# A change to a kernel

A Trainium2 kernel in Tile for eight cores. Each change is traced through the code before it is run; then its result is given, and at the end why.

## The inputs

From the reference program:

~~~python
D_MODEL = 1024
BATCH = 1
SEQ = 512
DEPTH = 1
N_MEM = 256
MEM_HEADS = 4
MEM_HEAD_DIM = 128
MEM_WIDTH = MEM_HEADS * MEM_HEAD_DIM
D_RNN = 3 * D_MODEL // 4
LRU_BLOCK = 64
N_LRU_BLOCKS = D_RNN // LRU_BLOCK
CONV_WIDTH = 4
LRU_C = 8.0
DIL_GROUPS = ((128, 1), (512, 4), (2048, 16))
N_DIL_GROUPS = len(DIL_GROUPS)
HEADS_PER_GROUP = 4
DIL_HEAD_DIM = 64
N_DIL_HEADS = N_DIL_GROUPS * HEADS_PER_GROUP
DIL_QKV_WIDTH = 3 * N_DIL_HEADS * DIL_HEAD_DIM
DIL_OUT_WIDTH = HEADS_PER_GROUP * DIL_HEAD_DIM
NUM_BUCKETS = 32
MAX_DISTANCE = 2048
N_BRANCHES = 3
D_FF = 4 * D_MODEL
EPS = 1e-6
NEG = -1e30
SPLITS = (D_RNN, 2 * D_RNN, 2 * D_RNN + DIL_QKV_WIDTH, 2 * D_RNN + DIL_QKV_WIDTH + MEM_WIDTH)
D_IN = 2 * D_RNN + DIL_QKV_WIDTH + MEM_WIDTH + N_BRANCHES * D_MODEL
kernel_name = "hybrid_rglru_dilated_attn_memxattn_block"
_drawn_inputs = setup_float32
def setup_float32(seed: int = 0) -> dict:
    key = jax.random.key(0)
    ks = jax.random.split(key, 24)
    f32 = jnp.float32
    def nrm(k, shape, fan_in):
        return jax.random.normal(k, shape, f32) * (fan_in ** -0.5)
    def gain(k, n):
        return 1.0 + 0.05 * jax.random.normal(k, (n,), f32)
    u = jax.random.uniform(ks[11], (D_RNN,), f32, 0.9, 0.999)
    sig = u ** (1.0 / LRU_C)
    lam = jnp.log(sig) - jnp.log1p(-sig)
    return {
        "x": jax.random.normal(ks[0], (BATCH, SEQ, D_MODEL), f32),
        "mem": jax.random.normal(ks[1], (BATCH, N_MEM, D_MODEL), f32),
        "g_mix": gain(ks[2], D_MODEL),
        "w_in": nrm(ks[3], (D_MODEL, D_IN), D_MODEL),
        "b_gate": 0.01 * jax.random.normal(ks[4], (N_BRANCHES * D_MODEL,), f32),
        "conv_w": nrm(ks[5], (CONV_WIDTH, D_RNN), CONV_WIDTH),
        "conv_b": 0.01 * jax.random.normal(ks[6], (D_RNN,), f32),
        "w_rg_a": nrm(ks[7], (N_LRU_BLOCKS, LRU_BLOCK, LRU_BLOCK), LRU_BLOCK),
        "b_rg_a": 0.01 * jax.random.normal(ks[8], (D_RNN,), f32),
        "w_rg_x": nrm(ks[9], (N_LRU_BLOCKS, LRU_BLOCK, LRU_BLOCK), LRU_BLOCK),
        "b_rg_x": 0.01 * jax.random.normal(ks[10], (D_RNN,), f32),
        "lru_lambda": lam,
        "w_lru_out": nrm(ks[12], (D_RNN, D_MODEL), D_RNN),
        "rel_bias": 0.1 * jax.random.normal(ks[13], (NUM_BUCKETS, N_DIL_HEADS), f32),
        "w_dil_out": nrm(ks[14], (DIL_OUT_WIDTH, D_MODEL), DIL_OUT_WIDTH),
        "g_mem": gain(ks[15], D_MODEL),
        "w_mem_kv": nrm(ks[16], (D_MODEL, 2 * MEM_WIDTH), D_MODEL),
        "w_mem_out": nrm(ks[17], (MEM_WIDTH, D_MODEL), MEM_WIDTH),
        "w_out": nrm(ks[18], (D_MODEL, D_MODEL), D_MODEL),
        "g_mlp": gain(ks[19], D_MODEL),
        "w_mlp_in": nrm(ks[20], (D_MODEL, D_FF), D_MODEL),
        "w_mlp_out": nrm(ks[21], (D_FF, D_MODEL), D_FF),
        "g_final": gain(ks[22], D_MODEL),
    }
def setup_float32(seed=0):
    import zlib
    import numpy as np
    out = dict(_drawn_inputs(seed))
    spreads = {}
    factors = {'g_mix': 2.949,
     'b_gate': 23.781,
     'conv_b': 3.254,
     'b_rg_a': 64.0,
     'b_rg_x': 57.903,
     'rel_bias': 6.605,
     'g_mem': 8.0,
     'g_mlp': 4.768}
    for name, (base, spread) in spreads.items():
        noise = np.random.default_rng([zlib.crc32(name.encode()), seed]).standard_normal(out[name].shape)
        drawn = base * np.exp(spread * noise) if base else spread * noise
        out[name] = __import__('jax').numpy.asarray(drawn.astype(out[name].dtype))
    for name, factor in factors.items():
        out[name] = (out[name] * factor).astype(out[name].dtype)
    return out
def setup_inputs():
    return {k: jnp.asarray(v).astype(jnp.bfloat16) for k, v in setup_float32(0).items()}
~~~

## The kernel

This version passes the check below.

~~~python
import math
import numpy as np
from contextlib import ExitStack
from concourse import mybir
import concourse.bass as bass
AF = mybir.ActivationFunctionType
ALU = mybir.AluOpType
AX = mybir.AxisListType
BF = mybir.dt.bfloat16
F32 = mybir.dt.float32
EPS = 1e-6
NEG = -1e30
def input_shard_spec():
    c8 = ("core_a", "core_b", "hbm")
    return {
        "w_lru_out": (None, c8),
        "w_dil_out": (None, c8),
        "w_mem_out": (None, c8),
        "w_out": (None, c8),
        "w_mlp_in": (None, c8),
        "w_mlp_out": (c8, None),
    }
def _bucket(d):
    d = np.asarray(d)
    df = np.maximum(d, 1).astype(np.float32)
    large = 16 + (np.log(df / np.float32(16)) / np.float32(math.log(128.0)) * np.float32(16)).astype(np.int32)
    large = np.minimum(large, 31)
    return np.where(d < 16, d, large)
def _strips():
    n = np.arange(256)
    m = 127 - n
    oh = np.zeros((33, 9 * 256), np.float32)
    for idx in range(9):
        if idx < 7:
            off = 4 * m + (3 - idx)
            ok = (off >= 0) & (off <= 128)
            b = _bucket(np.maximum(off, 0))
        else:
            ok = m >= 0
            if idx == 8:
                ok = ok & (m % 4 == 0)
            b = _bucket(np.maximum(m, 0) * 4)
        row = np.where(ok, b, 32)
        oh[row, idx * 256 + n] = 1.0
    return oh
def _bf16(a):
    import ml_dtypes
    return np.ascontiguousarray(a).astype(ml_dtypes.bfloat16)
def kernel(tc, ins, outs):
    nc = tc.nc
    out = outs[0]
    G = [list(range(8))]
    with ExitStack() as es:
        P = es.enter_context(tc.sbuf_pool(name="sb", bufs=1))
        W2 = es.enter_context(tc.sbuf_pool(name="wk", bufs=2))
        PS = es.enter_context(tc.psum_pool(name="ps", bufs=1))
        DR = es.enter_context(tc.tile_pool(name="dr", bufs=1, space=bass.MemoryType.DRAM))
        def T(shape, dt, name, tag=None):
            return P.tile(shape, dt, name=name, tag=tag or name)
        def MM(shape=(128, 512), dt=F32, name="mm"):
            return PS.tile(list(shape), dt, name=name, tag="mm", bufs=4)
        memall = T([128, 8, 256], BF, "memall")
        dilall = T([64, 8, 256], BF, "dilall")
        uall = [T([96, 8, 256], BF, f"uall{i}") for i in range(2)]
        mgall = [T([128, 8, 256], BF, f"mgall{i}") for i in range(2)]
        x2all = [T([128, 8, 256], BF, f"x2all{i}") for i in range(2)]
        rs = [T([128, 1024], BF, f"rs{i}") for i in range(3)]
        rs3 = [T([128, 512], BF, f"rs3{i}") for i in range(2)]
        fin = [T([128, 8, 256], BF, f"fin{i}") for i in range(2)]
        S, A, Q = nc.sync, nc.scalar, nc.gpsimd
        ET = mybir.EngineType
        es.enter_context(tc.manual_schedule(engines={ET.SP, ET.Activation, ET.PE, ET.DVE, ET.Pool}))
        x = ins["x"]
        xs = T([128, 4, 1024], BF, "xs")
        xv = x[0].rearrange("(i r) d -> i r d", r=4)
        tab = T([33, 12], BF, "tab")
        oh_d = nc.inline_tensor(_bf16(_strips()), name="onehot_strips")
        oh = T([33, 9 * 256], BF, "oh")
        V = T([8, 128], BF, "V")
        V2 = T([19, 128], BF, "V2")
        VR = T([8, 768], BF, "VR")
        nc.vector.memset(tab[:], NEG)
        for r in range(4):
            S.dma_start(out=xs[:, r, :], in_=xv[:, r, :])
        A.dma_start(out=tab[0:32, :], in_=ins["rel_bias"][:, :])
        A.dma_start(out=V[:, :], in_=ins["g_mix"].rearrange("(k p) -> k p", p=128))
        A.dma_start(out=VR[0:4, :], in_=ins["conv_w"][:, :])
        ident = T([128, 128], BF, "ident")
        Q.memset(ident[:], 1.0)
        Q.affine_select(ident[:], ident[:], pattern=[[-1, 128]], base=0, channel_multiplier=1,
                        compare_op=ALU.is_equal, fill=0.0)
        for j, nm in enumerate(("conv_b", "b_rg_a", "b_rg_x", "lru_lambda")):
            Q.dma_start(out=VR[4 + j:5 + j, :], in_=ins[nm][:].unsqueeze(0))
        junk = T([128, 512], BF, "junk")
        nc.vector.memset(junk[:], 0.0)
        pid = S.partition_id()
        h, odd, m_ = pid // 2, pid % 2, pid // 2
        pidp = nc.tensor.partition_id()
        hp, halfp = pidp // 2, pidp % 2
        pidv = nc.vector.partition_id()
        halfv, mv_ = pidv % 2, pidv // 2
        pida = A.partition_id()
        pidq = Q.partition_id()
        mq, oddq = pidq // 2, pidq % 2
        def warm(n, rhs, name):
            pw = MM(name="pw" + name)
            w = rhs.shape[-1]
            for _ in range(n):
                nc.tensor.matmul(pw[:, 0:w], lhsT=junk[:, 0:128], rhs=rhs, start=True, stop=True)
        warm(3, junk[:], "0")
        onesf = T([128, 128], F32, "onesf")
        nc.vector.memset(onesf[:], 1.0)
        wrg = []
        for nm in ("w_rg_a", "w_rg_x"):
            t = T([128, 96], BF, nm + "_s")
            nc.vector.memset(t[:], 0.0)
            wrg.append(t)
        xl = T([128, 515], BF, "xl")
        nc.vector.memset(xl[:, 0:3], 0.0)
        mhalf = T([128, 4], F32, "mhalf")
        nc.vector.memset(mhalf[:], -0.5)
        J = T([128, 128], BF, "J")
        Q.memset(J[:], 1.0)
        Q.affine_select(J[:], J[:], pattern=[[1, 128]], base=-127, channel_multiplier=1,
                        compare_op=ALU.is_equal, fill=0.0)
        wf = ins["w_rg_a"].rearrange("n a b -> (n a) b")
        Q.dma_start(out=wrg[0][0:64, 0:64], in_=wf[bass.ds((mq * 3 + oddq * 2) * 64, 64), :])
        Q.dma_start(out=wrg[0][64:96, 64:96], in_=wf[bass.ds((mq * 3 + 1) * 64 + oddq * 32, 32), bass.ds(oddq * 32, 32)])
        Q.dma_start(out=wrg[0][96:128, 64:96], in_=wf[bass.ds((mq * 3 + 1) * 64 + 32 - oddq * 32, 32), bass.ds(oddq * 32, 32)])
        wv_ = ins["w_in"].rearrange("(k p) c -> p k c", p=128)
        fbs = m_ * 192 + odd * 128
        hos = m_ * 192 + 64 + odd * 32
        hxs = m_ * 192 + 96 - odd * 32
        wxl = T([128, 8, 128], BF, "wxl")
        S.dma_start(out=wxl[:, :, 0:64], in_=wv_[:, :, bass.ds(fbs, 64)])
        S.dma_start(out=wxl[:, :, 64:96], in_=wv_[:, :, bass.ds(hos, 32)])
        S.dma_start(out=wxl[:, :, 96:128], in_=wv_[:, :, bass.ds(hxs, 32)])
        S.dma_start(out=oh[:], in_=oh_d[:, :])
        wgl = T([128, 8, 96], BF, "wgl")
        S.dma_start(out=wgl[:, :, 0:64], in_=wv_[:, :, bass.ds(fbs + 768, 64)])
        S.dma_start(out=wgl[:, :, 64:96], in_=wv_[:, :, bass.ds(hos + 768, 32)])
        S.dma_start(out=V2[0:8, :], in_=ins["g_mem"].rearrange("(k p) -> k p", p=128))
        S.dma_start(out=V2[8:16, :], in_=ins["g_mlp"].rearrange("(k p) -> k p", p=128))
        S.dma_start(out=V2[16:19, :], in_=ins["b_gate"].rearrange("(b d) -> b d", b=3)[:, bass.ds(pid * 128, 128)])
        wqk = T([128, 8, 6, 64], BF, "wqk")
        wvv = T([128, 8, 3, 64], BF, "wvv")
        for (i, col) in ((0, 0), (1, 256), (2, 768), (3, 1024), (4, 512), (5, 1280)):
            S.dma_start(out=wqk[:, :, i, :], in_=wv_[:, :, bass.ds(h * 64 + (1536 + col), 64)])
        ms = T([128, 2, 1024], BF, "ms")
        wqm = T([128, 8, 128], BF, "wqm")
        Bt = T([128, 7, 128], BF, "Bt")
        st_sb = T([1, 7 * 256], BF, "st_sb")
        st_d = DR.tile([1, 7 * 256], BF, name="st_d")
        stx = T([128, 2, 6], F32, "stx")
        hT = T([128, 8, 4, 128], BF, "hT")
        hTf = hT[:].rearrange("p k r i -> p k (r i)")
        tpx = [MM((128, 2, 4, 128), BF, f"tpx{j}") for j in range(4)]
        def sumsq(src, col):
            ja = W2.tile([128, 512], BF, name=f"ja{col}", tag="ja")
            jb = W2.tile([128, 512], BF, name=f"jb{col}", tag="jb")
            nc.scalar.activation(ja[:], src[:, 0:512], AF.Square, accum_out=stx[:, 0, col:col + 1])
            nc.vector.scalar_tensor_tensor(jb[:], src[:, 512:1024], 1.0, src[:, 512:1024], op0=ALU.mult,
                                           op1=ALU.mult, accum_out=stx[:, 1, col:col + 1])
        rst = T([128, 6], F32, "rst")
        r32 = T([128, 6], F32, "r32")
        vtt = PS.tile([128, 16], BF, name="vt", tag="sc", bufs=2)
        vt, vt2 = vtt[:, 0:8], vtt[:, 8:16]
        for r in range(4):
            for k in range(8):
                nc.tensor.transpose(tpx[k // 2][:, k % 2, r, :], xs[:, r, k * 128:(k + 1) * 128], ident[:])
            if r == 0:
                nc.tensor.transpose(vt, V[:], ident[0:8, 0:8])
            sumsq(xs[:, r, :], r)
        vec = T([128, 8], F32, "vec")
        nc.vector.tensor_copy(vec[:], vt)
        nc.vector.scalar_tensor_tensor(rst[:, 0:4], stx[:, 0, 0:4], 1024 * EPS, stx[:, 1, 0:4], op0=ALU.add, op1=ALU.add)
        Q.tensor_tensor(rst[:, 0:4], rst[:, 0:4], mhalf[:, 0:4], op=ALU.pow)
        wf = ins["w_rg_x"].rearrange("n a b -> (n a) b")
        Q.dma_start(out=wrg[1][0:64, 0:64], in_=wf[bass.ds((mq * 3 + oddq * 2) * 64, 64), :])
        Q.dma_start(out=wrg[1][64:96, 64:96], in_=wf[bass.ds((mq * 3 + 1) * 64 + oddq * 32, 32), bass.ds(oddq * 32, 32)])
        Q.dma_start(out=wrg[1][96:128, 64:96], in_=wf[bass.ds((mq * 3 + 1) * 64 + 32 - oddq * 32, 32), bass.ds(oddq * 32, 32)])
        for k in (0, 2, 1, 3, 4, 7, 5, 6):
            dst = hT[:, k, :, :]
            src = tpx[k // 2][:, k % 2, :, :]
            if k in (0, 1, 4, 5, 6):
                nc.vector.tensor_scalar(dst, src, vec[:, k:k + 1], None, op0=ALU.mult)
            else:
                nc.scalar.activation(dst, src, AF.Copy, scale=vec[:, k:k + 1])
        nc.vector.tensor_scalar(r32[:, 0:4], rst[:, 0:4], 32.0, None, op0=ALU.mult)
        vl = T([128, 8], F32, "vl")
        rbc = T([128, 512], F32, "rbc")
        dgh = T([128, 2, 4, 128], BF, "dgh")
        onesb = T([128, 128], BF, "onesb")
        Q.memset(onesb[:], 1.0)
        for r in range(4):
            nc.vector.tensor_scalar(dgh[:, 0, r, :], ident[:], r32[:, r:r + 1], None, op0=ALU.mult)
        VW = T([8, 128], BF, "VW")
        nc.vector.tensor_copy(VW[:, 0:64], VR[:, bass.ds(mv_ * 192 + halfv * 128, 64)])
        nc.vector.tensor_copy(VW[:, 64:96], VR[:, bass.ds(mv_ * 192 + 64 + halfv * 32, 32)])
        nc.vector.tensor_copy(VW[:, 96:128], VR[:, bass.ds(mv_ * 192 + 96 - halfv * 32, 32)])
        for r in range(4):
            nc.vector.scalar_tensor_tensor(dgh[:, 1, r, :], ident[:], r32[:, r:r + 1], dgh[:, 0, r, :], op0=ALU.mult, op1=ALU.subtract)
        ps_xl = MM(name="ps_xl")
        for n, k in enumerate((0, 2, 1, 3, 4, 5, 7, 6)):
            nc.tensor.matmul(ps_xl[:], lhsT=wxl[:, k, :], rhs=hTf[:, k, :], start=n == 0, stop=n == 7)
        ob = (1 - halfp) * 512
        pb0 = PS.tile([1, 1024], F32, name="pb0", tag="sc", bufs=2)
        t0_ = tab[:, bass.ds(hp, 1)]
        nc.tensor.matmul(pb0[:, 0:512], lhsT=t0_, rhs=oh[:, bass.ds(ob, 512)], start=True, stop=True)
        nc.tensor.matmul(pb0[:, 512:1024], lhsT=t0_, rhs=oh[:, bass.ds(ob + 512, 512)], start=True, stop=True)
        nc.tensor.transpose(vt2, VW[:], ident[0:8, 0:8])
        prx = MM(name="prx")
        for j in range(2):
            nc.tensor.matmul(prx[:], lhsT=onesb[:], rhs=dgh[:, j, :, :].rearrange("p r i -> p (r i)"), start=j == 0, stop=j == 1)
        nc.scalar.copy(rbc[:], prx[:])
        nc.vector.tensor_copy(vl[:], vt2)
        sp = T([128, 4], F32, "sp")
        nc.scalar.activation(sp[:, 0:1], vl[:, 7:8], AF.Abs)
        nc.scalar.activation(sp[:, 1:2], sp[:, 0:1], AF.Exp, scale=-1.0)
        nc.scalar.activation(sp[:, 1:2], sp[:, 1:2], AF.Ln, bias=1.0)
        dum = T([1, 1], F32, "dum")
        nc.scalar.activation(dum[:], mhalf[0:1, 0:1], AF.Gelu_apprx_tanh)
        psg = MM((96, 512), F32, "ps_gl")
        for k in range(8):
            nc.tensor.matmul(psg[:], lhsT=wgl[:, k, :], rhs=hTf[:, k, :], start=k == 0, stop=k == 7)
        pb1 = PS.tile([1, 768], F32, name="pb1", tag="sc", bufs=2)
        nc.tensor.matmul(pb1[:, 0:256], lhsT=t0_, rhs=oh[:, bass.ds(ob + 1024, 256)], start=True, stop=True)
        nc.tensor.matmul(pb1[:, 256:512], lhsT=tab[:, bass.ds(hp + 4, 1)], rhs=oh[:, 1792:2048], start=True, stop=True)
        nc.tensor.matmul(pb1[:, 512:768], lhsT=tab[:, bass.ds(hp + 8, 1)], rhs=oh[:, 2048:2304], start=True, stop=True)
        cdiag = T([128, 4, 128], BF, "cdiag")
        for k in range(4):
            nc.vector.tensor_scalar(cdiag[:, k, :], ident[:], vl[:, k:k + 1], None, op0=ALU.mult)
        nc.vector.tensor_tensor(xl[:, 3:515].rearrange("p (i r) -> p r i", r=4), ps_xl[:].rearrange("p (r i) -> p r i", r=4),
                                rbc[:].rearrange("p (r i) -> p r i", r=4), op=ALU.mult)
        S.dma_start(out=ms[:], in_=ins["mem"][0].rearrange("(t p) d -> p t d", p=128))
        for g in range(3):
            S.dma_start(out=wvv[:, :, g, :], in_=wv_[:, :, bass.ds(h * 64 + (1536 + 1536 + g * 256), 64)])
        gsb = T([96, 512], BF, "gsb")
        nc.vector.tensor_tensor(gsb[:], psg[:], rbc[0:96, :], op=ALU.mult)
        nc.vector.tensor_copy(st_sb[:, 1024:1792], pb1[:])
        hb = T([128, 5], F32, "hb")
        nc.vector.tensor_scalar(hb[:, 3:5], vl[:, 5:7], 0.5, None, op0=ALU.mult)
        nc.vector.tensor_scalar(sp[:, 2:3], vl[:, 7:8], -1.0, 0.0, op0=ALU.mult, op1=ALU.max)
        c4 = T([128, 2], F32, "c4")
        nc.vector.tensor_scalar(c4[:, 0:1], sp[:, 2:3], sp[:, 1:2], 4.0, op0=ALU.add, op1=ALU.mult)
        nc.vector.tensor_scalar(c4[:, 1:2], c4[:, 0:1], -1.0, None, op0=ALU.mult)
        rbh = T([128, 256], F32, "rbh")
        nc.vector.tensor_copy(rbh[:], rbc[:, bass.ds(halfv * 256, 256)])
        rmine = T([128, 2], F32, "rmine")
        nc.vector.tensor_copy(rmine[:], r32[:, bass.ds(halfv * 2, 2)])
        smq = T([128, 2], F32, "smq")
        nc.vector.tensor_scalar(smq[:], rmine[:], float(128 ** -0.5), None, op0=ALU.mult)
        cc = es.enter_context(tc.collective(replica_groups=G, sems=15,
                           shared_outs=[t[:] for t in (memall, dilall, *uall, *mgall, *x2all, *rs, *rs3, *fin)]))
        ps = MM(name="ps_conv")
        for k in range(4):
            nc.tensor.matmul(ps[:], lhsT=cdiag[:, k, :], rhs=xl[:, k:k + 512], start=k == 0, stop=k == 3)
        xc = T([128, 512], BF, "xc")
        nc.scalar.activation(xc[:], ps[:], AF.Identity, bias=vl[:, 4:5])
        nc.scalar.copy(st_sb[:, 0:1024], pb0[:])
        S.dma_start(out=st_d[:], in_=st_sb[:])
        S.dma_start(out=wqm[:], in_=wv_[:, :, bass.ds(h * 128 + 3840, 128)])
        st0 = st_d[0, :]
        S.dma_start(out=Bt[:], in_=bass.AP(st0.tensor, st0.offset, [[1, 128], [256, 7], [1, 128]]))
        wkv = T([128, 8, 2, 128], BF, "wkv")
        wkvv = ins["w_mem_kv"].rearrange("(k p) c -> p k c", p=128)
        for j in range(2):
            S.dma_start(out=wkv[:, :, j, :], in_=wkvv[:, :, bass.ds(h * 128 + j * 512, 128)])
        wgt = T([128, 8, 3, 128], BF, "wgt")
        for b in (1, 0, 2):
            S.dma_start(out=wgt[:, :, b, :], in_=wv_[:, :, bass.ds(pid * 128 + (4352 + b * 1024), 128)])
        wdo = T([64, 4, 128], BF, "wdo")
        S.dma_start(out=wdo[:], in_=ins["w_dil_out"].rearrange("(k p) c -> p k c", p=64))
        wlo = T([96, 4, 2, 128], BF, "wlo")
        wl = ins["w_lru_out"].rearrange("(m q) c -> q m c", q=192)
        S.dma_start(out=wlo[:, :, 0, :], in_=wl[0:96])
        S.dma_start(out=wlo[0:64, :, 1, :], in_=wl[128:192])
        S.dma_start(out=wlo[64:96, :, 1, :], in_=wl[96:128])
        wmo = T([128, 4, 128], BF, "wmo")
        S.dma_start(out=wmo[:], in_=ins["w_mem_out"].rearrange("(k p) c -> p k c", p=128))
        wo = T([128, 8, 128], BF, "wo")
        S.dma_start(out=wo[:], in_=ins["w_out"].rearrange("(p k) c -> p k c", k=8))
        w1 = T([128, 8, 512], BF, "w1")
        w1v = ins["w_mlp_in"].rearrange("(k p) c -> p k c", p=128)
        for j in range(4):
            S.dma_start(out=w1[:, 2 * j:2 * j + 2, :], in_=w1v[:, 2 * j:2 * j + 2, :])
        gfb = T([128, 256], BF, "gfb")
        g = ins["g_final"]
        for c in range(4):
            S.dma_start(out=gfb[c::4, :], in_=bass.AP(g, c * 256, [[0, 32], [1, 256]]))
        en = np.zeros((128, 135), np.float32)
        for q in range(128):
            en[q, 8 * (q % 16) + 7] = 1.0
        cmb_n = (np.arange(128)[:, None] // 4 == np.arange(128)[None, :] // 4).astype(np.float32)
        E_d = nc.inline_tensor(_bf16(en), name="sel_e")
        C_d = nc.inline_tensor(cmb_n, name="comb_rows")
        Esel = T([128, 135], BF, "Esel")
        S.dma_start(out=Esel[:], in_=E_d[:, :])
        comb = T([128, 128], F32, "comb")
        S.dma_start(out=comb[:], in_=C_d[:, :])
        hm = [hTf[:, k, bass.ds(halfp * 256, 256)] for k in range(8)]
        ps_q01 = MM((128, 256), F32, "ps_q01")
        for k in range(8):
            nc.tensor.matmul(ps_q01[:], lhsT=wqk[:, k, 0:2, :], rhs=hm[k], start=k == 0, stop=k == 7)
        psa = MM((96, 512), F32, "ps_ra")
        nc.tensor.matmul(psa[:], lhsT=wrg[0][:], rhs=xc[:], start=True, stop=True)
        psi = MM((96, 512), F32, "ps_ri")
        nc.tensor.matmul(psi[:], lhsT=wrg[1][:], rhs=xc[:], start=True, stop=True)
        thr = T([96, 512], F32, "thr")
        thi = T([96, 512], F32, "thi")
        nc.scalar.activation(thr[:], psa[:], AF.Tanh, scale=0.5, bias=hb[0:96, 3:4])
        la = T([96, 512], F32, "la")
        nc.scalar.activation(thi[:], psi[:], AF.Tanh, scale=0.5, bias=hb[0:96, 4:5])
        tl = T([96, 512], F32, "tl")
        q01 = T([64, 2, 256], BF, "q01")
        for j in range(2):
            nc.vector.scalar_tensor_tensor(q01[:, j, :], ps_q01[64 * j:64 * j + 64, :], 0.125, rbh[64 * j:64 * j + 64, :],
                                           op0=ALU.mult, op1=ALU.mult)
        gl = T([96, 512], BF, "gl")
        nc.scalar.activation(gl[:], gsb[:], AF.Gelu_apprx_tanh)
        Q.tensor_scalar(gl[:], gl[:], 0.5, None, op0=ALU.mult)
        for t in range(2):
            jm = W2.tile([128, 1024], BF, name="jm", tag="jm")
            nc.vector.scalar_tensor_tensor(jm[:], ms[:, t, :], 1.0, ms[:, t, :], op0=ALU.mult, op1=ALU.mult,
                                           accum_out=stx[:, 0, 4 + t:5 + t])
        nc.scalar.activation(la[:], thr[:], AF.Exp, scale=c4[0:96, 1:2], bias=c4[0:96, 1:2])
        nc.scalar.activation(tl[:], thr[:], AF.Tanh, scale=c4[0:96, 0:1], bias=c4[0:96, 0:1])
        k0T = T([64, 512], BF, "k0T")
        k1T = T([64, 256], BF, "k1T")
        ps = MM(name="ps_k01")
        for k in range(8):
            nc.tensor.matmul(ps[:], lhsT=wqk[:, k, 2:4, :], rhs=hTf[:, k, :], start=k == 0, stop=k == 7)
        m2 = T([96, 512], F32, "m2")
        nc.vector.tensor_scalar(rst[:, 4:6], stx[:, 0, 4:6], 1024 * EPS, None, op0=ALU.add)
        Q.tensor_tensor(rst[:, 4:6], rst[:, 4:6], mhalf[:, 0:2], op=ALU.pow)
        Q.tensor_tensor(m2[:], la[:], la[:], op=ALU.mult)
        nc.vector.tensor_tensor(k0T[:], ps[0:64, :], rbc[0:64, :], op=ALU.mult)
        nc.vector.tensor_tensor(k1T[:], ps[64:128, bass.ds(halfv * 256, 256)], rbh[64:128, :], op=ALU.mult)
        q2T = T([64, 256], BF, "q2T")
        k2T = T([64, 256], BF, "k2T")
        ps = MM((128, 256), F32, "ps_qk2")
        for k in range(8):
            nc.tensor.matmul(ps[:], lhsT=wqk[:, k, 4:6, :], rhs=hm[k], start=k == 0, stop=k == 7)
        nc.vector.scalar_tensor_tensor(q2T[:], ps[0:64, :], 0.125, rbh[0:64, :], op0=ALU.mult, op1=ALU.mult)
        nc.vector.tensor_tensor(k2T[:], ps[64:128, :], rbh[64:128, :], op=ALU.mult)
        nc.vector.tensor_scalar(r32[:, 4:6], rst[:, 4:6], 32.0, None, op0=ALU.mult)
        dgam = T([128, 2, 128], F32, "dgam")
        for r in range(2):
            nc.vector.tensor_scalar(dgam[:, r, :], ident[:], r32[:, 4 + r:5 + r], None, op0=ALU.mult)
        v0 = T([128, 4, 64], BF, "v0")
        ps_v0 = MM((128, 4, 64), F32, "ps_v0")
        for r in range(4):
            for k in range(8):
                nc.tensor.matmul(ps_v0[:, r, :], lhsT=hT[:, k, r, :], rhs=wvv[:, k, 0, :], start=k == 0, stop=k == 7)
        v12 = T([128, 2, 2, 64], BF, "v12")
        ps_v12 = MM((128, 2, 2, 64), F32, "ps_v12")
        for t in range(2):
            for k in range(8):
                nc.tensor.matmul(ps_v12[:, t, :, :], lhsT=hTf[:, k, bass.ds(halfp * 256 + t * 128, 128)],
                                 rhs=wvv[:, k, 1:3, :], start=k == 0, stop=k == 7)
        ix = T([96, 512], F32, "ix")
        for r in range(4):
            nc.scalar.activation(v0[:, r, :], ps_v0[:, r, :], AF.Copy, scale=r32[:, r:r + 1])
        nc.vector.scalar_tensor_tensor(ix[:], thi[:], 1.0, xc[0:96, :], op0=ALU.add, op1=ALU.mult)
        nc.vector.scalar_tensor_tensor(m2[:], m2[:], 1.0, tl[:], op0=ALU.add, op1=ALU.mult)
        for t in range(2):
            nc.scalar.activation(v12[:, t, :, :], ps_v12[:, t, :, :], AF.Copy, scale=rmine[:, t:t + 1])
        nc.scalar.activation(m2[:], m2[:], AF.Sqrt)
        Q.tensor_tensor(ix[:], ix[:], m2[:], op=ALU.mult)
        memT = T([128, 8, 2, 128], BF, "memT")
        memTf = memT[:].rearrange("p k t i -> p k (t i)")
        vt3 = MM((128, 19), BF, "vt3")
        nc.tensor.transpose(vt3[:], V2[:], ident[0:19, 0:19])
        vec2 = T([128, 19], F32, "vec2")
        nc.vector.tensor_copy(vec2[:], vt3[:])
        nc.vector.tensor_scalar(hb[:, 0:3], vec2[:, 16:19], 0.5, None, op0=ALU.mult)
        tpm = [MM((128, 4, 2, 128), BF, f"tpm{j}") for j in range(2)]
        for t in range(2):
            for k in range(8):
                nc.tensor.transpose(tpm[k // 4][:, k % 4, t, :], ms[:, t, k * 128:(k + 1) * 128], ident[:])
        rbm = T([128, 256], F32, "rbm")
        prm = MM((128, 256), F32, "prm")
        for r in range(2):
            nc.tensor.matmul(prm[:, r * 128:(r + 1) * 128], lhsT=onesf[:], rhs=dgam[:, r, :], start=True, stop=True)
        for k in range(8):
            dst = memT[:, k, :, :]
            src = tpm[k // 4][:, k % 4, :, :]
            nc.vector.tensor_scalar(dst, src, vec2[:, k:k + 1], None, op0=ALU.mult)
        nc.scalar.copy(rbm[:], prm[:])
        nc.scalar.activation(dum[:], mhalf[0:1, 0:1], AF.Tanh)
        scs = []
        for t in range(2):
            sc = PS.tile([128, 768], F32, name="sc", tag="sc", bufs=2)
            tt = slice(t * 128, (t + 1) * 128)
            nc.tensor.matmul(sc[:, 0:512], lhsT=J[:], rhs=Bt[:, 1 - t:5 - t, :], start=True, stop=False)
            nc.tensor.matmul(sc[:, 512:768], lhsT=J[:], rhs=Bt[:, 5:7, :], start=True, stop=False)
            scs.append(sc)
        for t in range(2):
            sc, tt = scs[t], slice(t * 128, (t + 1) * 128)
            nc.tensor.matmul(sc[:, 0:512], lhsT=q01[:, 0, tt], rhs=k0T[:], start=False, stop=True)
            nc.tensor.matmul(sc[:, 512:640], lhsT=q01[:, 1, tt], rhs=k1T[:, tt], start=False, stop=False)
            nc.tensor.matmul(sc[:, 640:768], lhsT=q2T[:, tt], rhs=k2T[:, tt], start=False, stop=True)
        qmT = T([128, 256], F32, "qmT")
        ps = MM((128, 256), F32, "ps_qm")
        for k in range(8):
            nc.tensor.matmul(ps[:], lhsT=wqm[:, k, :], rhs=hm[k], start=k == 0, stop=k == 7)
        pbs, sms = [], []
        kmT = T([128, 256], F32, "kmT")
        ps_km = MM((128, 256), F32, "ps_km")
        for k in range(8):
            nc.tensor.matmul(ps_km[:], lhsT=wkv[:, k, 0, :], rhs=memTf[:, k, :], start=k == 0, stop=k == 7)
        for t in range(2):
            sm = W2.tile([128, 4], F32, name="sm", tag="sm")
            nc.vector.tensor_reduce(sm[:, 0:1], scs[t][:], axis=AX.X, op=ALU.max)
            nc.vector.tensor_scalar(sm[:, 1:2], sm[:, 0:1], -1.0, None, op0=ALU.mult)
            pb = W2.tile([128, 768], BF, name="pb", tag="pbt")
            nc.scalar.activation(pb[:], scs[t][:], AF.Exp, bias=sm[:, 1:2], accum_out=sm[:, 2:3])
            pbs.append(pb)
            sms.append(sm)
            if t == 0:
                nc.scalar.copy(qmT[:], ps[:])
        nc.vector.tensor_tensor(kmT[:], ps_km[:], rbm[:], op=ALU.mult)
        for t in range(2):
            nc.vector.reciprocal(sms[t][:, 3:4], sms[t][:, 2:3])
            nc.vector.tensor_scalar(pbs[t][:], pbs[t][:], sms[t][:, 3:4], None, op0=ALU.mult)
        gth = T([128, 3, 512], BF, "gth")
        hv = [slice(0, 256), slice(256, 512)]
        def gate_mm(b, t):
            ps = MM(shape=(128, t.stop - t.start), name="ps_gt")
            for k in range(8):
                nc.tensor.matmul(ps[:], lhsT=wgt[:, k, b, :], rhs=hTf[:, k, t], start=k == 0, stop=k == 7)
            return ps
        def gate_act(b, t, ps):
            zg = W2.tile([128, 512], F32, name="zg", tag="zg")
            nc.vector.tensor_tensor(zg[:, t], ps[:], rbc[:, t], op=ALU.mult)
            nc.scalar.activation(gth[:, b, t], zg[:, t], AF.Tanh, scale=0.5, bias=hb[:, b:b + 1])
        odil = T([64, 256], BF, "odil")
        tps, pos = [], []
        def dil_tp(t):
            tp = MM((128, 6, 128), BF, "tpp")
            for b in range(6):
                nc.tensor.transpose(tp[:, b, :], pbs[t][:, b * 128:(b + 1) * 128], ident[:])
            PT = W2.tile([128, 6, 128], BF, name="PT", tag="PT")
            nc.vector.tensor_copy(PT[:], tp[:])
            tps.append(PT)
        po_d = MM((64, 2, 128), F32, "po")
        def dil_pv(t):
            for b in range(6):
                vv = v0[:, b, :] if b < 4 else v12[:, t, b - 4, :]
                nc.tensor.matmul(po_d[:, t, :], lhsT=vv, rhs=tps[t][:, b, :], start=b == 0, stop=b == 5)
        pg1 = gate_mm(1, hv[0])
        dil_tp(0)
        scms = []
        for t in range(2):
            scm = PS.tile([128, 256], F32, name="scm", tag="sc", bufs=2)
            nc.tensor.matmul(scm[:], lhsT=qmT[:, t * 128:(t + 1) * 128], rhs=kmT[:], start=True, stop=True)
            scms.append(scm)
        vm = T([128, 2, 128], BF, "vm")
        ps_vm = MM((128, 2, 128), F32, "ps_vm")
        for t in range(2):
            for k in range(8):
                nc.tensor.matmul(ps_vm[:, t, :], lhsT=memT[:, k, t, :], rhs=wkv[:, k, 1, :], start=k == 0, stop=k == 7)
        pbm, smm = [], []
        for t in range(2):
            sm = W2.tile([128, 4], F32, name="smm", tag="smm")
            nc.vector.tensor_reduce(sm[:, 0:1], scms[t][:], axis=AX.X, op=ALU.max)
            nc.vector.tensor_scalar(sm[:, 1:2], sm[:, 0:1], smq[:, t:t + 1], -1.0, op0=ALU.mult, op1=ALU.mult)
            pb = W2.tile([128, 256], BF, name="pbm", tag="pbm")
            nc.scalar.activation(pb[:], scms[t][:], AF.Exp, bias=sm[:, 1:2], scale=smq[:, t:t + 1], accum_out=sm[:, 2:3])
            pbm.append(pb)
            smm.append(sm)
        for t in range(2):
            nc.scalar.activation(vm[:, t, :], ps_vm[:, t, :], AF.Copy, scale=r32[:, 4 + t:5 + t])
        hl = T([96, 512], F32, "hl")
        u = T([96, 512], BF, "u")
        nc.vector.tensor_tensor_scan(hl[:], la[:], ix[:], 0.0, op0=ALU.mult, op1=ALU.add)
        Q.tensor_tensor(u[:].rearrange("p (r i) -> p r i", r=4), gl[:].rearrange("p (r i) -> p r i", r=4),
                                hl[:].rearrange("p (i r) -> p r i", r=4), op=ALU.mult)
        for t in range(2):
            nc.vector.reciprocal(smm[t][:, 3:4], smm[t][:, 2:3])
            nc.vector.tensor_scalar(pbm[t][:], pbm[t][:], smm[t][:, 3:4], None, op0=ALU.mult)
        dil_tp(1)
        dil_pv(0)
        omem = T([128, 256], BF, "omem")
        tp = MM((128, 2, 2, 128), BF, "tpm2")
        for t in range(2):
            for b in range(2):
                nc.tensor.transpose(tp[:, t, b, :], pbm[t][:, b * 128:(b + 1) * 128], ident[:])
        PTm = T([128, 2, 2, 128], BF, "PTm")
        nc.vector.tensor_copy(PTm[:], tp[:])
        dil_pv(1)
        nc.scalar.copy(odil[:].rearrange("p (t q) -> p t q", t=2), po_d[:])
        tx = PS.tile([128, 4, 128], BF, name="txr", tag="sc", bufs=2)
        for r in range(4):
            nc.tensor.transpose(tx[:, r, :], xs[:, r, bass.ds(pidp * 128, 128)], ident[:])
        xT = T([128, 512], BF, "xT")
        po = MM((128, 2, 128), F32, "pom")
        for t in range(2):
            for b in range(2):
                nc.tensor.matmul(po[:, t, :], lhsT=vm[:, b, :], rhs=PTm[:, t, b, :], start=b == 0, stop=b == 1)
        nc.scalar.copy(omem[:].rearrange("p (t q) -> p t q", t=2), po[:])
        gate_act(1, hv[0], pg1)
        nc.scalar.copy(xT[:], tx[:].rearrange("p r i -> p (r i)"))
        pg0 = gate_mm(0, hv[0])
        gate_act(0, hv[0], pg0)
        def fold(k0, k1):
            for k in range(k0, k1):
                nc.vector.tensor_scalar(w1[:, k, :], w1[:, k, :], vec2[:, 8 + k:9 + k], None, op0=ALU.mult)
        fold(0, 3)
        pg2 = gate_mm(2, hv[0])
        gate_act(2, hv[0], pg2)
        fold(3, 6)
        if True:
            sem = list(cc.sems)
            def bc(dst, src, **kw):
                sm_ = sem.pop(0)
                inc = cc.remote_dma_broadcast_einops(dst, src, remote_sem=sm_, **kw)
                cc.wait_inc(sm_, inc, acquire=[dst])
            AG = dict(repeat="R p f -> S p R f")
            bc(uall[0][:], u[:, hv[0]], **AG)
            bc(dilall[:], odil[:], **AG)
            bc(memall[:], omem[:], **AG)
            bc(uall[1][:], u[:, hv[1]], **AG)
            w2 = T([128, 4, 1024], BF, "w2")
            w2v = ins["w_mlp_out"].rearrange("(k p) c -> p k c", p=128)
            for j in range(2):
                Q.dma_start(out=w2[:, j, :], in_=w2v[:, j, :])
            dv = dilall[:].rearrange("p (h f) t -> p h f t", f=2)
            mv = memall[:].rearrange("p (h f) t -> p h f t", f=2)
            m_d = T([128, 512], F32, "m_d", "thr")
            m_l = T([128, 512], F32, "m_l", "thi")
            m_m = T([128, 512], F32, "m_m", "tl")
            mg = T([128, 512], BF, "mg")
            def branch(w, src, n, t, nm):
                py = MM((128, 256), name=nm)
                for j in range(n):
                    nc.tensor.matmul(py[:], lhsT=w(j), rhs=src(j), start=j == 0, stop=j == n - 1)
                return py
            def merge_l(i):
                t = hv[i]
                py = branch(lambda j: wlo[:, j // 2, j % 2, :], lambda j: uall[i][:, j, :], 8, t, "ps_yl")
                nc.vector.scalar_tensor_tensor(m_l[:, t], gth[:, 0, t], 1.0, py[:], op0=ALU.add, op1=ALU.mult)
            def merge_d(i):
                t = hv[i]
                py = branch(lambda j: wdo[:, j, :], lambda j: dv[:, j, i, :], 4, t, "ps_yd")
                nc.vector.scalar_tensor_tensor(m_d[:, t], gth[:, 1, t], 1.0, py[:], op0=ALU.add, op1=ALU.mult)
                nc.vector.tensor_tensor(m_l[:, t], m_l[:, t], m_d[:, t], op=ALU.add)
            def merge_m(i):
                t = hv[i]
                py = branch(lambda j: wmo[:, j, :], lambda j: mv[:, j, i, :], 4, t, "ps_ym")
                nc.vector.scalar_tensor_tensor(m_m[:, t], gth[:, 2, t], 1.0, py[:], op0=ALU.add, op1=ALU.mult)
                nc.vector.tensor_tensor(mg[:, t], m_l[:, t], m_m[:, t], op=ALU.add)
                bc(mgall[i][:], mg[:, t], repeat="R (a b) f -> S (R a) b f", sizes={"a": 16})
            x2 = T([128, 512], BF, "x2")
            def resid(i):
                px2 = MM((128, 256), F32, "ps_x2")
                for j in range(8):
                    nc.tensor.matmul(px2[:], lhsT=wo[:, j, :], rhs=mgall[i][:, j, :], start=j == 0, stop=j == 7)
                nc.vector.scalar_tensor_tensor(x2[:, hv[i]], px2[:], 0.5, xT[:, hv[i]], op0=ALU.mult, op1=ALU.add)
                bc(x2all[i][:], x2[:, hv[i]], **AG)
            merge_l(0)
            merge_d(0)
            merge_m(0)
            for b in (0, 2):
                pg = gate_mm(b, hv[1])
                gate_act(b, hv[1], pg)
                if b == 0:
                    fold(6, 8)
            for j in range(2, 4):
                Q.dma_start(out=w2[:, j, :], in_=w2v[:, j, :])
            merge_l(1)
            resid(0)
            gate_act(1, hv[1], gate_mm(1, hv[1]))
            merge_d(1)
            merge_m(1)
            epst = T([128, 2], F32, "epst")
            nc.vector.memset(epst[:], EPS)
            nc.scalar.activation(epst[:, 1:2], epst[:, 0:1], AF.Sqrt)
            x2o = [T([128, 8, 16, 2, 4], BF, f"x2o{i}") for i in range(2)]
            for i in range(2):
                Q.memset(x2o[i][:], 0.0)
            hid = T([128, 4, 512], BF, "hid", "oh")
            snd = T([128, 4, 1024], BF, "snd", "xs")
            ss = [T([128, 8], F32, f"ss{i}") for i in range(2)]
            x2t = [T([128, 256], F32, f"x2t{i}") for i in range(2)]
            x3 = [T([128, 256], F32, f"x3{i}") for i in range(2)]
            yo = [T([128, 256], BF, f"yo{i}") for i in range(2)]
            jk = T([128, 256], BF, "jk")
            ov = out[0].rearrange("s d -> (s d)").rearrange("(p x f) -> p x f", p=128, x=2)
            def up(i, f):
                ps = MM((128, 256), F32, "ps_h")
                for k in range(8):
                    nc.tensor.matmul(ps[:], lhsT=w1[:, k, f * 128:(f + 1) * 128], rhs=x2all[i][:, k, :], start=k == 0, stop=k == 7)
                rl = W2.tile([128, 256], BF, name="rl", tag="rl")
                nc.scalar.activation(rl[:], ps[:], AF.Relu)
                nc.vector.tensor_tensor(hid[:, f, hv[i]], rl[:], rl[:], op=ALU.mult)
            def own(i):
                for c in range(4):
                    for r in range(2):
                        nc.vector.tensor_copy(x2o[i][:, 2 * c:2 * c + 2, :, r, c],
                                              x2all[i][:, 2 * c:2 * c + 2, bass.ds(pidv * 16 + r * 128, 16)])
            def own_mm(i):
                px = PS.tile([128, 256], F32, name="ps_xo", tag="sc", bufs=2)
                for kk in range(2):
                    for c in range(4):
                        nc.tensor.matmul(px[:, kk * 128:(kk + 1) * 128],
                                         lhsT=x2o[i][:, 2 * c + kk].rearrange("p a r c -> p (a r c)"),
                                         rhs=ident[:], start=c == 0, stop=c == 3)
                nc.vector.tensor_copy(x2t[i][:], px[:])
                nc.scalar.activation(jk[:], x2t[i][:], AF.Square, accum_out=ss[i][:, 0:1])
            def own_stat(i):
                pc = MM((128, 1), F32, "ps_c")
                nc.tensor.matmul(pc[:], lhsT=comb[:], rhs=ss[i][:, 0:1], start=True, stop=True)
                nc.vector.tensor_scalar(ss[i][:, 1:2], pc[:], 1.0 / 1024, EPS, op0=ALU.mult, op1=ALU.add)
                nc.vector.reciprocal(ss[i][:, 2:3], ss[i][:, 1:2])
            def down(r, dh):
                ps = MM(name="ps_o")
                for f in range(4):
                    nc.tensor.matmul(ps[:], lhsT=hid[:, f, r * 128:(r + 1) * 128],
                                     rhs=w2[:, f, dh * 512:(dh + 1) * 512], start=f == 0, stop=f == 3)
                d0 = dh * 512
                if r == 3:
                    nc.vector.tensor_copy(snd[:, r, d0:d0 + 256], ps[:, 0:256])
                    nc.scalar.copy(snd[:, r, d0 + 256:d0 + 512], ps[:, 256:512])
                    bc(rs3[dh][:], snd[:, r, d0:d0 + 512], rearrange="R (S a) f -> S (R a) f")
                elif dh == 0:
                    nc.vector.tensor_copy(snd[:, r, 0:512], ps[:])
                else:
                    nc.scalar.copy(snd[:, r, 512:1024], ps[:])
                    bc(rs[r][:], snd[:, r, :], rearrange="R (S a) f -> S (R a) f")
            def total(i):
                prs = PS.tile([128, 256], F32, name="prs", tag="sc", bufs=2)
                for n in range(8):
                    r, c = n // 4, n % 4
                    t = 4 * r + c
                    if 2 * i + r < 3:
                        src = rs[2 * i + r][:, c * 256:(c + 1) * 256]
                    else:
                        src = rs3[c // 2][:, (c % 2) * 256:(c % 2 + 1) * 256]
                    nc.tensor.matmul(prs[:], lhsT=Esel[:, 7 - t:135 - t], rhs=src, start=n == 0, stop=n == 7)
                nc.vector.scalar_tensor_tensor(x3[i][:], prs[:], ss[i][:, 2:3], x2t[i][:], op0=ALU.mult, op1=ALU.add)
                nc.scalar.activation(jk[:], x3[i][:], AF.Square, accum_out=ss[i][:, 3:4])
            def norm(i):
                pc2 = MM((128, 1), F32, "ps_c2")
                nc.tensor.matmul(pc2[:], lhsT=comb[:], rhs=ss[i][:, 3:4], start=True, stop=True)
                nc.scalar.activation(ss[i][:, 5:6], pc2[:], AF.Sqrt, scale=1.0 / 1024, bias=epst[:, 0:1])
                nc.vector.reciprocal(ss[i][:, 7:8], ss[i][:, 5:6])
                nc.vector.scalar_tensor_tensor(yo[i][:], x3[i][:], ss[i][:, 7:8], gfb[:], op0=ALU.mult, op1=ALU.mult)
                bc(fin[i][:], yo[i][:], repeat="R (a b) f -> S (R a) b f", sizes={"a": 16})
            def store(i):
                (S if i else Q).dma_start(out=ov[:, i, :], in_=fin[i][:].rearrange("p b f -> p (b f)"))
            up(0, 0)
            up(0, 1)
            own(0)
            up(0, 2)
            resid(1)
            up(0, 3)
            own_mm(0)
            down(0, 0)
            own_stat(0)
            down(0, 1)
            down(1, 0)
            down(1, 1)
            up(1, 0)
            own(1)
            up(1, 1)
            up(1, 2)
            total(0)
            up(1, 3)
            own_mm(1)
            norm(0)
            down(2, 0)
            own_stat(1)
            down(2, 1)
            down(3, 0)
            down(3, 1)
            store(0)
            total(1)
            norm(1)
            store(1)
~~~

## The check

Each version is built for the chip and then run in the instruction-level simulator with its race detector on. The run must end, and the outputs must be finite and agree with the reference within bounds. A version can fail by a data race, a semaphore race, a deadlock, NaN or inf, wrong values, a read of memory that it has not written, or a refusal by the build. The simulator fills memory that was never written with NaN and refuses most reads of bytes that still belong to an earlier tile. Tile gives a tile its slot at its first write; tiles of one tag take their slots in the order in which the code first writes them, while other ready work may be reordered; a deadlock over slots is found when the kernel is built.

## Change 1, to the kernel above

~~~diff
--- before.py
+++ after.py
@@ -1,4 +1,5 @@
 import math
+from concourse.replica_groups import get_cc_xor_peer_info
 import numpy as np
 from contextlib import ExitStack
 from concourse import mybir
@@ -66,7 +67,7 @@
         x2all = [T([128, 8, 256], BF, f"x2all{i}") for i in range(2)]
         rs = [T([128, 1024], BF, f"rs{i}") for i in range(3)]
         rs3 = [T([128, 512], BF, f"rs3{i}") for i in range(2)]
-        fin = [T([128, 8, 256], BF, f"fin{i}") for i in range(2)]
+        fin = [nc.dram_tensor(f"fin{i}", [8, 128, 256], BF).ap() for i in range(2)]
         S, A, Q = nc.sync, nc.scalar, nc.gpsimd
         ET = mybir.EngineType
         es.enter_context(tc.manual_schedule(engines={ET.SP, ET.Activation, ET.PE, ET.DVE, ET.Pool}))
@@ -251,7 +252,7 @@
         smq = T([128, 2], F32, "smq")
         nc.vector.tensor_scalar(smq[:], rmine[:], float(128 ** -0.5), None, op0=ALU.mult)
         cc = es.enter_context(tc.collective(replica_groups=G, sems=15,
-                           shared_outs=[t[:] for t in (memall, dilall, *uall, *mgall, *x2all, *rs, *rs3, *fin)]))
+                           shared_outs=[t[:] for t in (memall, dilall, *uall, *mgall, *x2all, *rs, *rs3)] + fin))
         ps = MM(name="ps_conv")
         for k in range(4):
             nc.tensor.matmul(ps[:], lhsT=cdiag[:, k, :], rhs=xl[:, k:k + 512], start=k == 0, stop=k == 3)
@@ -517,6 +518,17 @@
                 inc = cc.remote_dma_broadcast_einops(dst, src, remote_sem=sm_, **kw)
                 cc.wait_inc(sm_, inc, acquire=[dst])
             AG = dict(repeat="R p f -> S p R f")
+            def to_first(dst, src):
+                sm_ = sem.pop(0)
+                for arm in tc.SwitchCoreId([ET.Pool], n=128):
+                    r = arm.logical % 8
+                    to = get_cc_xor_peer_info(arm.logical, r, node_id_4=arm.node_id_4)
+                    cc.remote_dma(dst[r], src, remote_sem=sm_, pid=to.peer_pid, routing_id=to.peer_routing_id,
+                                  dma_engine_mask=to.peer_dma_mask)
+                    if r == 0:
+                        inc = sum(bin(get_cc_xor_peer_info(arm.logical + j, j, node_id_4=arm.node_id_4).peer_dma_mask).count("1")
+                                  for j in range(8))
+                        cc.wait_inc(sm_, inc, acquire=[dst])
             bc(uall[0][:], u[:, hv[0]], **AG)
             bc(dilall[:], odil[:], **AG)
             bc(memall[:], omem[:], **AG)
@@ -646,9 +658,9 @@
                 nc.scalar.activation(ss[i][:, 5:6], pc2[:], AF.Sqrt, scale=1.0 / 1024, bias=epst[:, 0:1])
                 nc.vector.reciprocal(ss[i][:, 7:8], ss[i][:, 5:6])
                 nc.vector.scalar_tensor_tensor(yo[i][:], x3[i][:], ss[i][:, 7:8], gfb[:], op0=ALU.mult, op1=ALU.mult)
-                bc(fin[i][:], yo[i][:], repeat="R (a b) f -> S (R a) b f", sizes={"a": 16})
+                to_first(fin[i], yo[i][:])
             def store(i):
-                (S if i else Q).dma_start(out=ov[:, i, :], in_=fin[i][:].rearrange("p b f -> p (b f)"))
+                (S if i else Q).dma_start(out=ov[:, i, :], in_=fin[i].rearrange("s p f -> (s p f)").rearrange("(a b) -> a b", a=128))
             up(0, 0)
             up(0, 1)
             own(0)
~~~

### Trace

1. The hunks in order.
 - Import of `get_cc_xor_peer_info`.
 - `fin`: two SBUF tiles [128, 8, 256] become two DRAM tensors [8, 128, 256] in bf16, named `fin0` and `fin1`.
 - `shared_outs`: the tile list loses `*fin` and gains the two DRAM APs.
 - New `to_first(dst, src)`: one semaphore, a per-core switch on Pool, one `remote_dma` per core, and a `wait_inc` only under `r == 0`.
 - `norm`: the broadcast of `yo[i]` becomes `to_first(fin[i], yo[i][:])`.
 - `store`: the source becomes a flat view of the DRAM `fin[i]`.

2. Is the semaphore list long enough? `sem = list(cc.sems)` holds 15. The pops are `uall` 2, `dilall` 1, `memall` 1, `mgall` 2, `x2all` 2, `rs` 3, `rs3` 2 and `to_first` 2. That is 15, so the last pop leaves the list empty. Both `to_first` calls trace `sem.pop(0)` once, outside the loop over arms, so every core names the same semaphore for the same `i`.

3. Do the element orders agree? The old form sent row q = 8a + b of core R to partition 16R + a, block b. Flat, that is (16R + a)·2048 + b·256 + f = R·32768 + q·256 + f. The new form writes `dst[r]`, [128, 256], at r·32768 + p·256 + f, which is the same offset. `src` is `yo[i]`, [128, 256] bf16, so the shapes match. The store view splits 8·128·256 = 262144 elements as 128 × 2048. `ov` comes from 524288 elements as [128, 2, 2048], so `ov[:, i, :]` is [128, 2048]. Layout is preserved on a core that has all eight slots.

4. Which core receives? By its name the helper gives the peer at logical XOR r.
 - Core 0: r = 0, peer 0, slot 0.
 - Core 3: r = 3, peer 3 XOR 3 = 0, slot 3.
 - Core 7: r = 7, peer 0, slot 7.
 All eight sends go to core 0, into eight disjoint slots of 65536 bytes. No two writes overlap.

5. Does the wait on core 0 count every sender? With `arm.logical` = 0 the sum runs j = 0..7 and takes the mask for sender j with XOR j, which is the call that sender makes for its own `dma_engine_mask`. The threshold is therefore the sum of the senders' mask bits. How `remote_dma` increments internally is not printed. On the face of the lines both sides are built from the same masks, and core 0's wait requires every contribution.

6. Could core 0's Pool stall forever inside the arm for `fin[0]`? Its own send is written before its `wait_inc`. The other cores reach their send after `total(0)`, which reads `rs[0]` and `rs[1]`. These were issued by `down(0, 1)` and `down(1, 1)`, ahead of `norm(0)` in core 0's code. No sender needs a later `rs[2]` or `rs3` from core 0 before sending half 0. For half 1, all `rs` sends precede `norm(1)` on every core. There is no cycle in these lines.

7. Is a DRAM destination legal? The remote path writes from SBUF `yo[i]` through DMA, and the Trainium skill counts a remote DMA into HBM among the remote writes. No compute engine touches `fin`. The store is DRAM to DRAM in one dtype, on SP or Pool, with a [128, 2048] shape on both sides. SBUF use falls by 2 × 4096 bytes per partition. Whether `shared_outs` accepts these APs is decided by code that is not printed.

8. What orders the store on core 0? `cc.wait_inc(sm_, inc, acquire=[dst])` names all of `dst` as acquired, and `store(i)` reads `fin[i]`. For i = 0 the store is on Pool, behind the arm; for i = 1 it is on SP and relies on the acquire as a tracked dependency. DMA order on a queue would not be enough, but the full semaphore count is the completion condition, as the skill says of DMA. On core 0 the read has its producers behind that wait.

9. What does core 3 read in `store(0)`? `store` has no condition on the core: `(S if i else Q).dma_start(out=ov[:, i, :], in_=fin[i]...)` is issued on all eight. On core 3 the arm executes only the `remote_dma` to core 0; the branch `if r == 0` is absent. The writers of core 3's `fin0` would have to be senders whose XOR lands on 3, and step 4 gives none. There is no memset of `fin` and no local copy of core 3's `yo[0]` into it. The old line broadcast to every core, with the wait and acquire on every core, and those deliveries are gone for cores 1 to 7.

10. Could `fin` be one buffer seen by all cores? It is made by a plain `nc.dram_tensor(f"fin{i}", [8, 128, 256], BF).ap()`, and the send selects a core by `peer_pid` and `peer_routing_id`, so each core has its own. Cores 1 to 7 thus read 524288 bytes of never-written DRAM per half and copy them into their `out`. The simulator fills such memory with NaN.

11. Does anything excuse those seven cores? Only a harness that takes `out` from core 0 and ignores both the copies and the reads elsewhere. `input_shard_spec` places inputs; no printed line says which core's output is compared. The check as stated names a read of memory not written as a failure by itself.

12. Weighing. Layout, slots, semaphore count and order on core 0 hold. The fault that follows from the printed lines is certain on every schedule: cores 1 to 7 store a `fin[i]` that nobody writes there. It should be met first at `store(0)` as a never-written read, with NaN in the output as its second face. The main doubt is a check that looks at core 0 alone. The forecast is a failure on the unwritten read.

Verdict before the run: it reads memory that it has not written, or goes out of bounds (chance of passing: 36 in 100).

### Result

The version produced NaN or inf.

~~~text
concourse.bass_interp.WorkerFailure: Worker process crashed during simulation: 2 (exit code 1), 3 (exit code 1), 4 (exit code 1), 5 (exit code 1), 7 (exit code 1), 8 (exit code 1)
Worker 2 raised bass_rust.NonfiniteError: fin0 has 262144 nan elements, 100%
(The other workers' errors are in this exception's `raised`, and on stderr.)
~~~

## Trying a fix

Step 9 already found this: `store` is issued on every core, while only the core at `r == 0` receives. The message's `fin0` with 262144 NaN elements, 100%, is step 3's 8·128·256, wholly unwritten in worker 2. A repair can confine both stores to the receiving core, by the same test.

~~~diff
--- before.py
+++ after.py
@@ -661,5 +661,7 @@
                 to_first(fin[i], yo[i][:])
             def store(i):
-                (S if i else Q).dma_start(out=ov[:, i, :], in_=fin[i].rearrange("s p f -> (s p f)").rearrange("(a b) -> a b", a=128))
+                for arm in tc.SwitchCoreId([ET.Pool], n=128):
+                    if arm.logical % 8 == 0:
+                        Q.dma_start(out=ov[:, i, :], in_=fin[i].rearrange("s p f -> (s p f)").rearrange("(a b) -> a b", a=128))
             up(0, 0)
             up(0, 1)
~~~

Only the core that all eight senders address now reads `fin[i]`, after the count that `wait_inc` announces, so the unwritten read goes away on the other seven. The new risks are arms with no instruction in them, the second store's move from SP to Pool, and a check that also looks at `out` on cores 1 to 7, which stays unwritten there. The last is the main doubt, as no printed line says whose output is compared. Chance of passing: 70 in 100.

The patched version passed the check.

The run confirms that gating both stores to the receiving core removes the unwritten read, that arms with no instruction build, and that the check does not need `out` from cores 1 to 7; nothing was run on a chip. The patch cures the fault. It gives up SP as the issuer of `store(1)`, which the fault did not require: the `S if i else Q` choice could stay with a gate on each engine. No other printed line reads `fin`.

## Why change 1 failed

The rule comes from the check's NaN fill together with the code's send targets: where a push is the only writer of a buffer, the buffer may be read only on the cores that the push reaches. The join after the arms pads the other cores' count, so they read rather than hang. In the first kernel `bc(fin[i][:], ...)` delivered to every core, which protected the ungated store.

On a chip only the checker objects: core 0's data is complete and acquired, while the other cores would copy leftover bytes into outputs that are not needed.

The trace in hindsight. The forecast was right about the cause: steps 4 and 9 decided it, with step 10's seven unfed cores. False on the kind: step 12, "met first at `store(0)` as a never-written read, with NaN in the output as its second face"; the message is a `NonfiniteError` on `fin0` itself. Step 8, "For i = 0 the store is on Pool, behind the arm", is no ordering: `wait_inc` executes nothing by default, and `acquire=[dst]` holds both stores. For the same reason step 6's stall inside the arm cannot arise. Step 11's doubt settles in part: the patched version, whose other cores store nothing, passes, so their outputs are not needed, while the read of their empty `fin[i]` was not ignored. Steps 5 and 7 left increment and `shared_outs` internals open; the patched version keeps both.

To carry over. When a broadcast is narrowed to a single receiver, list for every other core each later read of that buffer and check that it is gated to the receiver or that something else writes those bytes on that core first.
